# A change to a kernel

A Trainium2 kernel in raw Bass for eight cores. Each change is traced through the code before it is run; then its result is given, and at the end why.

## The inputs

From the reference program:

~~~python
D_MODEL = 1024
BATCH = 2
SEQ = 8192
DEPTH = 2
N_MIXERS = 2
CONV_WIDTH = 31
POOL_WINDOWS = (2, 4, 8, 16)
N_POOL_GROUPS = len(POOL_WINDOWS)
POOL_GROUP_DIM = D_MODEL // N_POOL_GROUPS
D_FF = ((8 * D_MODEL // 3 + 255) // 256) * 256
N_ADA = 6
EPS = 1e-6
N_CONV_LAYERS = (DEPTH + 1) // 2
N_POOL_LAYERS = DEPTH // 2
def setup_inputs(seed: int = 0) -> dict:
    key = jax.random.key(seed)
    ks = iter(jax.random.split(key, 32))
    D, F = D_MODEL, D_FF
    nrm = lambda shape, s: jax.random.normal(next(ks), shape, jnp.float32) * s
    return {
        "x": nrm((BATCH, SEQ, D), 1.0),
        "c": nrm((BATCH, D), 1.0),
        "ada_w": nrm((DEPTH, D, N_ADA * D), 0.5 * D ** -0.5),
        "ada_b": nrm((DEPTH, N_ADA * D), 0.01),
        "norm_mix_g": 1.0 + nrm((DEPTH, D), 0.02),
        "norm_ffn_g": 1.0 + nrm((DEPTH, D), 0.02),
        "conv_w1": nrm((N_CONV_LAYERS, D, 2 * D), D ** -0.5),
        "conv_b1": nrm((N_CONV_LAYERS, 2 * D), 0.01),
        "conv_wdw": nrm((N_CONV_LAYERS, CONV_WIDTH, D), CONV_WIDTH ** -0.5),
        "conv_bdw": nrm((N_CONV_LAYERS, D), 0.01),
        "conv_ln_g": 1.0 + nrm((N_CONV_LAYERS, D), 0.02),
        "conv_ln_b": nrm((N_CONV_LAYERS, D), 0.01),
        "conv_w2": nrm((N_CONV_LAYERS, D, D), D ** -0.5),
        "conv_b2": nrm((N_CONV_LAYERS, D), 0.01),
        "pool_w": nrm((N_POOL_LAYERS, N_POOL_GROUPS, POOL_GROUP_DIM, POOL_GROUP_DIM), POOL_GROUP_DIM ** -0.5),
        "pool_ls": 1.0 + nrm((N_POOL_LAYERS, D), 0.02),
        "ffn_w_gate": nrm((DEPTH, D, F), D ** -0.5),
        "ffn_w_up": nrm((DEPTH, D, F), D ** -0.5),
        "ffn_w_down": nrm((DEPTH, F, D), F ** -0.5),
        "final_g": 1.0 + nrm((D,), 0.02),
    }
~~~

## The kernel

This version passes the check below. Parts that the changes do not touch are left out, as marked.

~~~python
import numpy as np
import contextlib
import concourse.bass as bass
import concourse.mybir as mybir
from concourse.bass_utils import run_bass_kernel_spmd
F32 = mybir.dt.float32
BF16 = mybir.dt.bfloat16
U8 = mybir.dt.uint8
AF = mybir.ActivationFunctionType
ALU = mybir.AluOpType
DSIZE = {F32: 4, BF16: 2, U8: 1}
D = 1024
NCH = 8
# ... lines 14 to 16 left out
TOK = 2048
PH = 8
HB = 6
NB = HB + TOK // PH
NT = NB * PH
TB0 = [0, 54, 106, 158, 210]
TNB = [54, 52, 52, 52, 52]
NTL = len(TB0)
TILES = list(range(NTL))
SKIP = {"a1": 0, "a3": 4, "f0": 4, "pm": 4, "f1": 6, "fin": 6}
NG = 8
# ... lines 28 to 34 left out
ADA_BLK = 512
N_ADA_BLK = 6 * D // ADA_BLK
POOL_W = (2, 4, 8, 16)
QB = [12, 13, 13, 13, 13]
# ... lines 39 to 46 left out
class Ev:
    def __init__(self, sem, keys, step=1):
        self.sem = sem
        self.at = {k: step * (i + 1) for i, k in enumerate(keys)}
def blocks(k, j):
    lo = SKIP[k] if j == 0 else 0
    return TB0[j] + lo, TNB[j] - lo
def ncols(k, j):
    return PH * blocks(k, j)[1]
def spread(groups, steps):
    out, s = [], 0
    for g in range(groups):
        k = -(-(steps - s) // (groups - g))
# ... lines 60 to 66 stand in the diff
    for n, (t, lo, hi) in enumerate([(base, 0, 1)] + list(tracks)):
        w = [(PE_LEN if n == 0 else CHAIN_LEN).get(s[0], 0) for s in t]
        total, at = max(1, sum(w)), 0
        for s, v in zip(t, w):
            out.append((lo + (hi - lo) * (at + (v / 2 if n == 0 else 0)) / total, n, s))
            at += v
    return [s for _, _, s in sorted(out, key=lambda v: v[:2])]
def sq(k, j):
    return [("sq", k, j, c) for c in range(NCH)]
def norm(k, j):
    return [("st", k, j), ("rt", k, j), ("rc", k, j)] + [("sc", k, j, c) for c in range(NCH)]
# ... lines 78 to 84 left out
def ffn_unit(unit, before, k=None):
    dn = [("dn",) + before + (do,) for do in range(NCH)] if before else []
    dn = with_squares(dn, k, before[2]) if k else dn
    if not unit:
        return dn
    out = []
    for fi, share in enumerate(spread(PIECES[unit[1]][1], len(dn))):
# ... lines 92 to 109 stand in the diff
    after = {i: [] for i in range(len(base))}
    for c, at in enumerate(((1, 2), (3, 4), (5, 6), (8, 9), (10, 11), (13, 14), (18, 19))):
        for g in range(NG):
            after[at[g // 4]].append(("conv", c, g))
    for c, at in ((2, 3), (3, 5), (4, 7), (5, 10), (6, 12), (7, 15)):
        for q in range(4):
            after[at + q // 2].append(("cm", c, q))
# ... lines 117 to 132 stand in the diff
        if 2 <= k < NTL + 2:
            out += norm("f0", k - 2)[:2]
            tracks.append((norm("f0", k - 2)[2:], 0, 0.45))
        if k < NTL:
# ... lines 137 to 144 stand in the diff
            tracks.append(([("wt", 0, 2)], 0, 1))
        pw2 = with_squares([("pw2", k - 1, do) for do in range(NCH)], "f0", k - 1) if 1 <= k <= NTL else []
        u = ffn_unit(units[k - 3], units[k - 4] if k >= 4 else None) if k >= 3 else []
        base = weave(u, (pw2, 0.1, 1)) if u else pw2
        out += weave(base, *tracks) if base else [s for t in tracks for s in t[0]]
    before = units[-1]
# ... lines 151 to 164 left out
    for u, unit in enumerate(units):
        k = "pm" if before[:2] == (0, NP - 1) else None
        steps = ffn_unit(unit, before, k)
# ... lines 168 to 171 left out
        if 0 <= u - 3 < NTL:
            qs = [("q", u - 3, i, h) for i in range(-1 if u == 3 else 0, 4) for h in range(2)]
            mix = with_squares([("mix", u - 3, co) for co in range(NCH)], "f1", u - 3)
# ... lines 175 to 182 left out
        before = unit
# ... lines 184 to 199 left out
def build_nc():
    nc = bass.Bass("TRN2", target_bir_lowering=False)
    x_d = nc.dram_tensor("x", [128, NCH, NT], F32, kind="ExternalInput").ap()
    pv_d = nc.dram_tensor("pv", [128, NPV], F32, kind="ExternalInput").ap()
    adaw_d = nc.dram_tensor("adaw", [2, N_ADA_BLK, 128, NCH * ADA_BLK], F32, kind="ExternalInput").ap()
    w1_d = nc.dram_tensor("w1", [4, 128, NCH * 512], F32, kind="ExternalInput").ap()
    wv_d = nc.dram_tensor("wv", [128, NCH * TAP * PH], F32, kind="ExternalInput").ap()
    w2_d = nc.dram_tensor("w2", [128, NCH * D], F32, kind="ExternalInput").ap()
# ... lines 208 to 213 left out
    with contextlib.ExitStack() as st:
        SB_BYTES = 212480
        sb = st.enter_context(nc.sbuf_tensor("sb", [128, SB_BYTES], U8))
        ps = st.enter_context(nc.psum_tensor("ps", [128, 4096], F32))
        cur = [0]
        def carve(nbytes):
            a = cur[0]
            cur[0] = a + (nbytes + 63) // 64 * 64
            assert cur[0] <= SB_BYTES, ("SBUF overflow", cur[0])
            return a
        def view(off, shape, dt):
            n = int(np.prod(shape)) * DSIZE[dt]
            a = sb[:, off:off + n].bitcast(dt)
            if len(shape) == 2:
                a = a.rearrange("p (a b) -> p a b", a=shape[0])
            elif len(shape) == 3:
                a = a.rearrange("p (a b c) -> p a b c", a=shape[0], b=shape[1])
            return a
# ... lines 232 to 243 stand in the diff
        RS = [view(carve(NMAX * 4), [NMAX], F32) for _ in range(2)]
        TB = [view(carve(NMAX * 4), [NMAX], F32) for _ in range(2)]
        SG = [view(carve(NMAX * 4), [NMAX], F32) for _ in range(2)]
        SLOT = 3 * NCH * NF * 128 * 2
        SQ_BYTES = NCH * 416 * 2
        HA_off = carve(NCH * NT * 2)
        HA = view(HA_off, [NCH, NT], BF16)
        ADA4 = [view(HA_off + i * NCH * ADA_BLK * 2, [NCH, ADA_BLK], BF16) for i in range(4)]
# ... lines 252 to 258 stand in the diff
        CM = [view(CM_off + i * TAP * 256, [TAP, 16, PH], BF16) for i in range(2)]
        UP_off = CM_off + 2 * TAP * 256
        UP = [view(UP_off + i * NG * NB * 2, [NG, NB], BF16) for i in range(3)]
        SQ1 = view(UP_off + NG * NB * 2, [NCH, NMAX], BF16)
        assert UP_off + 3 * NG * NB * 2 <= R_off + 2 * SLOT + 320
        slot_off = [HA_off, R_off + SLOT, R_off]
        ring = []
        for b in slot_off:
            ring.append((view(b, [NCH, NF * 128], BF16),
                         view(b + NCH * NF * 128 * 2, [NCH, NF * 128], BF16),
                         view(b + 2 * NCH * NF * 128 * 2, [NF, D], BF16)))
        P_off = slot_off[1]
        PW = view(P_off, [4, 2, 256], BF16)
        BAND = view(P_off + 4096, [4, BANDC], BF16)
        Q = [view(P_off + 4096 + 3520 + i * D * 2, [D], BF16) for i in range(5)]
        SQP = view(P_off + 4096 + 3520 + 5 * D * 2, [NCH, 416], BF16)
        assert 4 * BANDC * 2 <= 3520 and 4096 + 3520 + 5 * D * 2 + SQ_BYTES <= SLOT
        ADA_off = carve(NCH * ADA_BLK * 2)
        ADA = view(ADA_off, [NCH, ADA_BLK], BF16)
        HM = view(ADA_off, [NCH, 416], BF16)
        Z_off = carve(2 * NF * 416 * 2)
        Z = [view(Z_off + i * NF * 416 * 2, [NF, 416], BF16) for i in range(2)]
        WV = view(Z_off, [NCH * TAP, PH], BF16)
        PSB = [ps[:, b * 512:(b + 1) * 512] for b in range(8)]
        def pv(name, i=0, n=1):
            return PVS[:, PV[name] + i: PV[name] + i + n]
        def mod_vec(L, v):
            return MOD[:, L, v * 8:(v + 1) * 8]
        def xv(k, j, c):
            t = X[:, c, PH * TB0[j]:PH * (TB0[j] + TNB[j])].rearrange("p (s b) -> p s b", s=PH)
            return t[:, :, TNB[j] - blocks(k, j)[1]:]
        def uv(k, j, c):
            b0, nb = blocks(k, j)
            return UV[:, c, :, b0:b0 + nb]
        ALL = order()
        def of(*kinds):
            return [s for s in ALL if s[0] in kinds]
        PAIR = of("pw1", "g")
# ... lines 297 to 307 stand in the diff
        for s in of("g"):
            if s[1:4] not in UNITS:
                UNITS.append(s[1:4])
        UNIT_I = {u: i for i, u in enumerate(UNITS)}
        RING = [(L, p) for L in (0, 1) for p in range(NP)]
        def sem(name):
            return st.enter_context(nc.semaphore(name))
        d_pv = sem("d_pv")
        d_x = [sem("d_x%d" % j) for j in TILES]
        d_ada4 = [sem("d_ada4_%d" % i) for i in range(4)]
        d_ada = sem("d_ada")
        d_wv = sem("d_wv")
        d_w1 = [sem("d_w1_%d" % i) for i in range(4)]
        d_w2 = [sem("d_w2_%d" % i) for i in range(2)]
        d_pw = sem("d_pw")
        d_up = [sem("d_up%d" % i) for i in range(3)]
        d_v = [sem("d_v%d" % i) for i in range(3)]
# ... lines 325 to 330 stand in the diff
        pe_u = Ev(sem("pe_u"), of("u"))
        pe_out = Ev(sem("pe_out"), OUT)
        pe_q = Ev(sem("pe_q"), of("q"))
        act_csil = Ev(sem("act_csil"), [0])
        act_sq = Ev(sem("act_sq"), of("sq"))
        act_mean = Ev(sem("act_mean"), TILES)
        act_rt = Ev(sem("act_rt"), of("rt"))
        act_tb = Ev(sem("act_tb"), TBS)
        act_sg = Ev(sem("act_sg"), PAIR)
        act_v = Ev(sem("act_v"), of("conv"))
        act_xb = Ev(sem("act_xb"), of("xb"))
# ... lines 342 to 347 stand in the diff
        dve_cen = Ev(sem("dve_cen"), of("ln"))
        dve_tb = Ev(sem("dve_tb"), TBS)
        dve_u = Ev(sem("dve_u"), of("pw1"))
        dve_mask = Ev(sem("dve_mask"), of("mask"))
        dve_cm = Ev(sem("dve_cm"), of("cm"))
        dve_x = Ev(sem("dve_x"), of("pw2", "dn", "mix"))
        dve_z = Ev(sem("dve_z"), of("u"))
        dve_y = Ev(sem("dve_y"), of("y"))
# ... lines 356 to 359 left out
        def sq_buf(k):
            return {"a1": SQ1, "a3": SQA, "pm": SQP}.get(k, SQF)
        def rs_buf(k):
# ... lines 363 to 368 stand in the diff
        def out_bank(s):
            return PSB[6 + OUT_I[s] % 2]
        def part(j, i):
# ... lines 372 to 383 left out
        with nc.Block() as block:
            @block.sync
            def _(e):
                def up_load(c):
                    e.wait_ge(dve_u.sem, dve_u.at["pw1", c, NTL - 1])
                    e.wait_ge(dve_mask.sem, dve_mask.at["mask", c])
                    if c == 0:
                        e.wait_ge(pe_stat.sem, pe_stat.at["st", "a1", NTL - 1])
                    if c >= 3:
                        e.wait_ge(d_v[c % 3], 16 * NG * (c // 3))
                    for g in range(NG):
                        e.dma_start(out=UP[c % 3][:, g, :],
                                    in_=UV[16 * g:16 * (g + 1), c].rearrange("p s b -> p (s b)")).then_inc(d_up[c % 3], 16)
                def v_store(c):
                    for g in range(NG):
                        e.wait_ge(act_v.sem, act_v.at["conv", c, g])
                        if g == 0:
                            e.wait_ge(d_up[c % 3], 16 * NG * (c // 3 + 1))
                        e.dma_start(out=UV[16 * g:16 * (g + 1), c, :, 4:NB], in_=UP[c % 3][:, g, 4:NB]).then_inc(d_v[c % 3], 16)
# ... lines 403 to 409 stand in the diff
                    e.dma_start(out=X[:, :, a:b], in_=x_d[:, :, a:b]).then_inc(d_x[j], 16)
                up_load(0)
                for c in range(1, NCH):
                    up_load(c)
                    v_store(c - 1)
                v_store(NCH - 1)
# ... lines 416 to 429 stand in the diff
                    L, b = divmod(i, N_ADA_BLK)
                    src = adaw_d[L, b].rearrange("p (k c) -> p k c", k=NCH)
                    if i < 4:
                        e.dma_start(out=ADA4[i], in_=src).then_inc(d_ada4[i], 16)
                        return
                    if i > 4:
# ... lines 436 to 446 stand in the diff
                    e.dma_start(out=W2[:, a * h:a * (h + 1), :],
                                in_=w2_d[:, a * h * D:a * (h + 1) * D].rearrange("p (k c) -> p k c", k=a)).then_inc(d_w2[h], 16)
                def weights(L, p):
# ... lines 450 to 453 left out
                    if r == 0:
                        e.wait_ge(pe_pw1.sem, pe_pw1.at["pw1", NCH - 1, NTL - 1])
                    elif r == 1:
                        for c in range(NCH - 3, NCH):
                            e.wait_ge(d_v[c % 3], 16 * NG * (c // 3 + 1))
                        e.wait_ge(pe_out.sem, pe_out.at["conv", NCH - 1, NG - 1])
                    elif r == 2:
                        e.wait_ge(pe_out.sem, pe_out.at["pw2", NTL - 1, NCH - 1])
                        e.wait_ge(pe_stat.sem, pe_stat.at["st", "a3", NTL - 1])
                    elif r == 7:
                        e.wait_ge(pe_out.sem, pe_out.at["mix", NTL - 1, NCH - 1])
                        e.wait_ge(pe_stat.sem, pe_stat.at["st", "pm", NTL - 1])
                    else:
                        e.wait_ge(pe_out.sem, pe_out.at[("dn",) + RING[r - 3] + (NTL - 1, NCH - 1)])
                    off = NCH * 128 * f0
                    e.dma_start(out=g[:, :, :nf * 128],
                                in_=wg_d[L, :, off:off + NCH * nf * 128].rearrange("p (k c) -> p k c", k=NCH)).then_inc(d_rg[0][s], 16)
                    e.dma_start(out=u[:, :, :nf * 128],
# ... lines 472 to 490 stand in the diff
                    elif s[0] == "w2":
                        w2(s[1])
                    elif s[0] == "wt":
                        weights(s[1], s[2])
                    elif s[0] == "pool":
                        e.wait_ge(pe_out.sem, pe_out.at["dn", 0, NP - 2, NTL - 1, NCH - 1])
# ... lines 497 to 499 left out
            def _(e):
# ... lines 501 to 516 left out
                def one_free(s):
                    i = ONE_I[s]
                    if i:
# ... lines 520 to 525 stand in the diff
                            e.wait_ge(dve_var.sem, dve_var.at[t[2], 1])
                def zero_free(s):
                    i = ZERO_I[s]
                    if i:
# ... lines 530 to 534 left out
                        else:
                            e.wait_ge(act_rt.sem, act_rt.at[("rt",) + t[1:]])
                def mods(s):
                    i = s[1]
                    if i < 4:
                        e.wait_ge(d_ada4[i], 16)
                        w = ADA4[i]
# ... lines 542 to 558 stand in the diff
                        for c in range(NCH):
                            e.wait_ge(act_sq.sem, act_sq.at["sq", k, j, c])
                            e.matmul(cols(PSB[0], n), ONESD, uv(k, j, c), start=c == 0, stop=c == NCH - 1)
                    bank = PSB[1] if k == "a3" else PSB[0]
                    for c in range(NCH):
                        e.wait_ge(act_sq.sem, act_sq.at["sq", k, j, c])
                        m = e.matmul(bank[:, :n], ONESD, sq_buf(k)[:, c, :n], start=c == 0, stop=c == NCH - 1)
                    m.then_inc(pe_stat.sem, 1)
                def pw1(s):
# ... lines 568 to 574 stand in the diff
                    pair_free(s)
# ... lines 576 to 582 stand in the diff
                        m = e.matmul(pg[:, :n], w[:, kc, 256 + jj * 128:256 + (jj + 1) * 128], HA[:, kc, a:a + n],
                                     start=kc == 0, stop=kc == NCH - 1)
                    m.then_inc(pe_pw1.sem, 1)
                def conv(s):
# ... lines 587 to 596 left out
                def pw2(s):
# ... lines 598 to 603 left out
                    for kc in range(NCH):
                        if do == 0:
                            e.wait_ge(act_tb.sem, act_tb.at["ln", j, kc])
# ... lines 607 to 609 left out
                def gate(s):
# ... lines 611 to 616 left out
                    for kc in range(NCH):
                        if p == 0 and fi == 0:
                            e.wait_ge(act_tb.sem, act_tb.at["sc", k, j, kc])
# ... lines 620 to 646 left out
                def q(s):
# ... lines 648 to 655 left out
                    for g in (2 * h, 2 * h + 1):
                        for kc in range(2):
                            if i <= 0:
                                e.wait_ge(act_tb.sem, act_tb.at["sc", "pm", j, 2 * g + kc])
# ... lines 660 to 662 left out
                def mix(s):
# ... lines 664 to 679 left out
                                     band_past(j, i, g).rearrange("p (s b) -> p s b", s=PH), start=False, stop=True)
                    m.then_inc(pe_out.sem, 1)
# ... lines 682 to 687 stand in the diff
                        pw1(s)
                    elif s[0] == "conv":
                        conv(s)
                    elif s[0] == "pw2":
                        pw2(s)
# ... lines 693 to 703 left out
            def _(e):
                def square(s):
                    _, k, j, c = s
                    n = ncols(k, j)
                    if c == 0:
# ... lines 709 to 712 left out
                        if k == "a1":
                            e.wait_ge(d_x[j], 16)
                        if k == "a3" and j == 0:
                            e.wait_ge(pe_out.sem, pe_out.at["conv", NCH - 1, NG - 1])
                        if k == "f0" and j == 0:
                            e.wait_ge(pe_pw1.sem, pe_pw1.at["pw1", NCH - 1, NTL - 1])
                        if k == "pm" and j == 0:
                            e.wait_ge(pe_out.sem, pe_out.at["dn", 0, NP - 2, NTL - 1, NCH - 1])
                    if k == "a3":
                        e.wait_ge(d_v[c % 3], 16 * NG * (c // 3 + 1))
                    if k == "f0":
                        e.wait_ge(dve_x.sem, dve_x.at["pw2", j, c])
                    if k == "pm":
                        e.wait_ge(dve_x.sem, dve_x.at["dn", 0, NP - 1, j, c])
                    if k == "f1":
                        e.wait_ge(dve_x.sem, dve_x.at["mix", j, c])
                    if k == "fin":
                        e.wait_ge(dve_x.sem, dve_x.at["dn", 1, NP - 1, j, c])
                    src = uv(k, j, c) if k == "a3" else xv(k, j, c)
                    e.activation(cols(sq_buf(k)[:, c], n), src, AF.Square).then_inc(act_sq.sem, 1)
                def root(s):
                    _, k, j = s
                    n = ncols(k, j)
                    rs = rs_buf(k)
                    same = [t for t in of("rt") if rs_buf(t[1]) is rs]
                    i = same.index(s)
                    e.wait_ge(pe_stat.sem, pe_stat.at["st", k, j])
                    if i:
# ... lines 741 to 746 stand in the diff
                        e.copy(MEAN[:, :n], PSB[0][:, :n]).then_inc(act_mean.sem, 1)
                        e.wait_ge(dve_var.sem, dve_var.at[j, 1])
                        e.activation(rs[:, :n], rs[:, :n], AF.Sqrt, bias=EPSB[:, 0:1]).then_inc(act_rt.sem, 1)
                    else:
                        e.activation(rs[:, :n], PSB[0][:, :n], AF.Sqrt, bias=EPSB[:, 0:1]).then_inc(act_rt.sem, 1)
                def normed(s):
# ... lines 753 to 765 stand in the diff
                        a = 0
                        if j == 0:
                            a = PH * 2
                            e.activation(cols(HM[:, c], a), src[:, :, 0:2], AF.Identity, bias=sh[:, c:c + 1],
                                         scale=gm[:, c:c + 1])
                            src = src[:, :, 2:]
                        src = src.rearrange("p s (i b) -> p s i b", i=4)
                        dst = HM[:, c, a:a + 4 * PH * QB[j]].rearrange("p (i s b) -> p s i b", i=4, s=PH)
                    e.activation(dst, src, AF.Identity, bias=sh[:, c:c + 1], scale=gm[:, c:c + 1]).then_inc(act_tb.sem, 1)
                def ln(s):
                    _, j, c = s
                    n = ncols("a3", j)
                    e.wait_ge(dve_tb.sem, dve_tb.at[s])
                    e.activation(uv("a3", j, c), cols(TB[TBS_I[s] % 2], n), AF.Silu, bias=pv("lnb", c),
                                 scale=pv("lng", c)).then_inc(act_tb.sem, 1)
# ... lines 781 to 789 left out
                def sigmoid(s):
                    _, oc, j = s
# ... lines 792 to 798 stand in the diff
                    e.wait_ge(pe_g.sem, pe_g.at[s])
                    e.activation(sg[:, :n], pair_banks(s)[0][:, :n], AF.Silu).then_inc(act_sg.sem, 1)
                def conv(s):
                    _, c, g = s
                    n = NB - 4
                    e.wait_ge(pe_out.sem, pe_out.at[s])
                    e.activation(UP[c % 3][:, g, 4:NB], out_bank(s)[:, :n], AF.Identity,
                                 bias=pv("bdw", c * NG + g)).then_inc(act_v.sem, 1)
                def x_bias(s):
# ... lines 808 to 814 stand in the diff
                    _, rows, buf = part(j, i)
                    e.wait_ge(pe_q.sem, pe_q.at[s])
                    if j:
                        e.wait_ge(pe_out.sem, pe_out.at["mix", j - 1, NCH - 1])
                    e.copy(buf[:rows, h * 512:(h + 1) * 512], PSB[1 - h][:rows, :]).then_inc(act_q.sem, 1)
                e.wait_ge(d_pv, 16)
                e.activation(CSIL, pv("c", 0, 8), AF.Silu).then_inc(act_csil.sem, 1)
                e.wait_ge(dve_const.sem, 3)
                for s in ALL:
                    if s[0] == "sq":
# ... lines 825 to 833 stand in the diff
                            e.wait_ge(dve_der.sem, dve_der.at[1, "gf"])
                        normed(s)
                    elif s[0] == "ln":
                        ln(s)
                    elif s[0] == "pw1":
# ... lines 839 to 848 left out
            def _(e):
                def mod(s):
                    L, b = divmod(s[1], N_ADA_BLK)
                    e.wait_ge(pe_mod.sem, pe_mod.at[s])
                    e.tensor_tensor(MOD[:, L, 4 * b:4 * b + 4], PSB[1][:, 0:4], pv("adab", L * 48 + 4 * b, 4),
# ... lines 854 to 862 stand in the diff
                        e.tensor_scalar(DER[:, L, 1, :], mod_vec(L, 2), 1.0, None, ALU.add).then_inc(dve_der.sem, 1)
                        e.wait_ge(dve_der.sem, dve_der.at[L, "gm"])
                        e.tensor_tensor(DER[:, L, 2, :], DER[:, L, 1, :], pv("b2" if L == 0 else "pls", 0, 8),
                                        ALU.mult).then_inc(dve_der.sem, 1)
                    elif which == "ffn":
                        e.scalar_tensor_tensor(DER[:, L, 3, :], mod_vec(L, 4), 1.0, pv("nfg", L * 8, 8), ALU.add,
# ... lines 869 to 874 stand in the diff
                    rs = rs_buf(k)
                    if k == "a3":
                        e.wait_ge(act_mean.sem, act_mean.at[j])
                        e.tensor_tensor(rs[:, :n], MEAN[:, :n], MEAN[:, :n], ALU.mult).then_inc(dve_var.sem, 1)
                        e.wait_ge(dve_var.sem, dve_var.at[j, 0])
                        e.tensor_tensor(rs[:, :n], PSB[1][:, :n], rs[:, :n], ALU.subtract).then_inc(dve_var.sem, 1)
                    e.wait_ge(act_rt.sem, act_rt.at[s])
                    e.reciprocal(rs[:, :n // 2], rs[:, :n // 2])
                def recip_rest(s):
# ... lines 884 to 886 left out
                    e.reciprocal(rs[:, n // 2:n], rs[:, n // 2:n]).then_inc(dve_rs.sem, 1)
                def tb_free(s):
                    i = TBS_I[s]
                    if i >= 2:
                        e.wait_ge(act_tb.sem, act_tb.at[TBS[i - 2]])
                    return TB[i % 2]
                def scaled(s):
                    _, k, j, c = s
                    n = ncols(k, j)
                    if c == 0:
# ... lines 897 to 902 stand in the diff
                    if c == 0:
                        e.wait_ge(dve_rs.sem, dve_rs.at["rc", "a3", j])
                    tb = tb_free(s)
                    e.tensor_tensor(cols(tb, n), uv("a3", j, c), cols(MEAN, n), ALU.subtract).then_inc(dve_cen.sem, 1)
                    e.wait_ge(dve_cen.sem, dve_cen.at[s])
                    e.tensor_tensor(tb[:, :n], tb[:, :n], rs_buf("a3")[:, :n], ALU.mult).then_inc(dve_tb.sem, 1)
                def glu(s):
# ... lines 910 to 916 stand in the diff
                    e.wait_ge(dve_u.sem, dve_u.at["pw1", c, 0])
                    e.tensor_scalar(UV[:, c, :, 0:HB], UV[:, c, :, 0:HB], pv("mask"), None, ALU.mult).then_inc(dve_mask.sem, 1)
                def conv_matrices(s):
# ... lines 920 to 923 left out
                    if c >= 2:
                        e.wait_ge(pe_out.sem, pe_out.at["conv", c - 2, NG - 1])
                    w = WV[:, c * TAP + q * n:c * TAP + (q + 1) * n, :]
                    e.tensor_tensor(CM[c % 2][:, q * n:(q + 1) * n],
                                    w.rearrange("p a (o r) -> p a o r", o=1).to_broadcast([128, n, 16, PH]),
                                    EQ.rearrange("p (o c r) -> p o c r", o=1, r=1).to_broadcast([128, n, 16, PH]),
                                    ALU.mult).then_inc(dve_cm.sem, 1)
                def product(s):
# ... lines 932 to 938 left out
                    e.wait_ge(act_sg.sem, act_sg.at[g])
                    e.tensor_tensor(z[:, fi, :n], pair_banks(s)[1][:, :n], SG[PAIR_I[g] % 2][:, :n],
                                    ALU.mult).then_inc(dve_z.sem, 1)
                def update(s, k, j, c, gate):
                    n = ncols(k, j)
                    e.wait_ge(pe_out.sem, pe_out.at[s])
                    e.scalar_tensor_tensor(xv(k, j, c), cols(out_bank(s), n), gate, xv(k, j, c), ALU.mult,
                                           ALU.add).then_inc(dve_x.sem, 1)
                def final(s):
                    _, j, c = s
                    n = ncols("fin", j)
                    if c == 0:
                        e.wait_ge(dve_rs.sem, dve_rs.at["rc", "fin", j])
                    e.wait_ge(act_sq.sem, act_sq.at["sq", "fin", j, c])
                    e.scalar_tensor_tensor(xv("fin", j, c), xv("fin", j, c), pv("fing", c), cols(RS[0], n), ALU.mult,
                                           ALU.mult).then_inc(dve_y.sem, 1)
                e.memset(ONESD, 1.0 / D).then_inc(dve_const.sem, 1)
                e.memset(EPSB, EPS).then_inc(dve_const.sem, 1)
                e.wait_ge(d_pv, 16)
                e.tensor_copy(EQ, pv("eq", 0, 16)).then_inc(dve_const.sem, 1)
                e.wait_ge(act_csil.sem, 1)
                e.tensor_copy(CACT, CSIL).then_inc(dve_const.sem, 1)
# ... lines 961 to 966 stand in the diff
                        recip(s)
# ... lines 968 to 974 stand in the diff
                        glu(s)
                    elif s[0] == "mask":
# ... lines 977 to 979 left out
                    elif s[0] == "pw2":
                        if s[2] == 0:
                            e.wait_ge(dve_der.sem, dve_der.at[0, "gm"])
# ... lines 983 to 986 left out
                    elif s[0] == "dn":
                        _, L, p, j, do = s
                        if j == 0 and do == 0 and p == 0:
                            e.wait_ge(dve_der.sem, dve_der.at[L, "gf"])
                        update(s, "f%d" % L, j, do, DER[:, L, 4, do:do + 1])
                    elif s[0] == "mix":
                        if s[2] == 0:
                            e.wait_ge(dve_der.sem, dve_der.at[1, "gm2"])
# ... lines 995 to 998 left out
def _chunked(v):
    v = np.asarray(v, np.float32)
    lead = v.shape[:-1]
    n = v.shape[-1] // 128
    return np.moveaxis(v.reshape(lead + (n, 128)), -1, 0)
# ... lines 1004 to 1019 left out
def prepare_inputs(x, c, ada_w, ada_b, norm_mix_g, norm_ffn_g, conv_w1, conv_b1, conv_wdw, conv_bdw,
# ... lines 1021 to 1024 left out
    B, S, _ = x.shape
# ... lines 1026 to 1029 left out
    w1 = np.asarray(conv_w1[0], f)
# ... lines 1031 to 1052 left out
        return np.concatenate(parts, axis=1)
# ... lines 1054 to 1071 left out
    for core in range(n_cores):
# ... lines 1073 to 1084 left out
        def put(name, arr):
            arr = np.asarray(arr, f).reshape(128, -1)
            pvv[:, PV[name]:PV[name] + arr.shape[1]] = arr
        put("c", _chunked(np.asarray(c, f)[b]))
# ... lines 1089 to 1095 stand in the diff
        put("b2", _chunked(np.asarray(conv_b2[0], f)))
        put("pls", _chunked(np.asarray(pool_ls[0], f)))
        put("fing", _chunked(np.asarray(final_g, f)))
        put("eq", eq)
        pvv[:, PV["mask"]] = 0.0 if k == 0 else 1.0
        in_maps.append({"x": xl, "pv": pvv, "adaw": adaw, "w1": w1l, "wv": wv, "w2": w2l, "wg": wgl, "wu": wul,
# ... lines 1102 to 1113 left out
    for core, r in enumerate(results):
# ... lines 1115 to 1119 left out
def kernel(**inputs):
    x = inputs["x"]
    B, S, _ = x.shape
# ... lines 1123 to 1127 left out
~~~

## The check

Each version is built for the chip and then run in the instruction-level simulator with its race detector on. The run must end, and the outputs must be finite and agree with the reference within bounds. A version can fail by a data race, a semaphore race, a deadlock, NaN or inf, wrong values, a read of memory that it has not written, or a refusal by the build. The simulator fills memory that was never written with NaN and refuses most reads of bytes that still belong to an earlier tile.

## Change 1, to the kernel above

~~~diff
--- before.py
+++ after.py
@@ -60,7 +60,7 @@
         out.append(list(range(s, s + k)))
         s += k
     return out
-PE_LEN = {"mods": 5, "st": 8, "pw1": 16, "conv": 3, "pw2": 8, "g": 8, "u": 8, "dn": 4, "q": 3, "mix": 5}
+PE_LEN = {"mods": 5, "bw": 5, "st": 8, "pw1": 16, "conv": 3, "pw2": 8, "g": 8, "u": 8, "dn": 4, "q": 3, "mix": 5}
 CHAIN_LEN = {"st": 0, "rt": 32, "rc": 8, "sc": 5, "ln": 7, "q": 9, "mix": 8, "sq": 3, "xb": 3, "y": 4, "mods": 6}
 def weave(base, *tracks):
     out = []
@@ -92,18 +92,19 @@
         out += [("g",) + unit + (fi,), ("u",) + unit + (fi,)] + [dn[i] for i in share]
     return out
 def first_order():
-    out = [("mods", 0)] + sq("a1", 0) + [("mods", 1), ("st", "a1", 0), ("rt", "a1", 0), ("rc", "a1", 0), ("mods", 2), ("mods", 3),
-                                         ("der", 0, "mix")] + [("sc", "a1", 0, c) for c in range(NCH)]
+    out = sq("a1", 0) + [("st", "a1", 0), ("rt", "a1", 0), ("rc", "a1", 0), ("mods", 2), ("mods", 3), ("der", 0, "mix")]
+    out += [("sc", "a1", 0, c) for c in range(NCH)]
     for j in TILES:
         steps = [("pw1", oc, j) for oc in range(4)]
         for oc in range(4 if j == 0 else 0):
             steps.insert(2 * oc + 1, ("mask", oc))
-        if j + 1 < NTL:
+        if j == 0:
+            nxt = sq("a1", 1) + norm("a1", 1)
+            steps = [("mods", 0), ("mods", 1), ("der", 0, "sh"), ("bw", 0)] + steps[:4] + [("bw", 1)] + steps[4:]
+            out += steps[:8] + nxt[:9] + steps[8:11] + nxt[9:11] + steps[11:] + nxt[11:]
+        elif j + 1 < NTL:
             nxt = sq("a1", j + 1) + norm("a1", j + 1)
-            if j == 0:
-                out += steps[:4] + nxt[:9] + steps[4:6] + nxt[9:11] + steps[6:] + nxt[11:]
-            else:
-                out += nxt[:8] + steps[:1] + nxt[8:11] + steps[1:2] + nxt[11:14] + steps[2:3] + nxt[14:17] + steps[3:] + nxt[17:]
+            out += nxt[:8] + steps[:1] + nxt[8:11] + steps[1:2] + nxt[11:14] + steps[2:3] + nxt[14:17] + steps[3:] + nxt[17:]
         else:
             out += steps
     base = [(oc, j) for oc in range(4, NCH) for j in TILES]
@@ -117,16 +118,16 @@
     for i in range(4, 9):
         after[1 + 4 * (i - 4)] += [("mods", i), ("ada", i + 1)]
     after[5].append(("der", 0, "gm"))
-    after[11].append(("w2", 0))
     for i, t in enumerate([("xb", j, c) for j in TILES for c in range(NCH)]):
         after[8 + i // 4].append(t)
     out += [("cm", c, q) for c in range(2) for q in range(4)]
     for i, (oc, j) in enumerate(base):
+        out += [("bw", oc // 2)] if j == 0 and oc % 2 == 0 else []
         out += [("pw1", oc, j)] + ([("mask", oc)] if j == 0 else []) + after[i]
     return out + [("conv", NCH - 1, g) for g in range(NG)]
 def order():
     out = first_order()
-    out += sq("a3", 0) + [("mods", 9), ("der", 0, "ffn"), ("w2", 1), ("wt", 0, 0), ("ada", 10)]
+    out += sq("a3", 0) + [("mods", 9), ("der", 0, "ffn"), ("ada", 10), ("w2", 1), ("wt", 0, 0)]
     units = [(0, 0, j) for j in TILES]
     for k in range(NTL + 3):
         tracks = []
@@ -137,8 +138,9 @@
             tracks.append((lnorm(k), 0.3 if k > 1 else 0, 0.95))
         if k + 1 < NTL:
             tracks.append((sq("a3", k + 1), 0.6, 1))
-        if k in (1, 2):
-            out += [("mods", 9 + k), ("ada", 10 + k)] + ([("der", 0, "gf")] if k == 2 else [])
+        if k in (2, 4):
+            n = 9 + k // 2
+            out += [("mods", n), ("ada", n + 1)] + ([("der", 0, "gf")] if k == 4 else [])
         if k == 4:
             tracks.append(([("wt", 0, 1)], 0, 1))
         if k == NTL + 1:
@@ -232,12 +234,15 @@
         def cols(buf, n):
             return buf[:, :n].rearrange("p (s b) -> p s b", s=PH)
         X = view(carve(NCH * NT * 4), [NCH, NT], F32)
-        UV = view(carve(NCH * NT * 2), [NCH, PH, NB], BF16)
+        UV_off = carve(NCH * NT * 2)
+        UV = view(UV_off, [NCH, PH, NB], BF16)
         PVS = view(carve(NPV * 4), [NPV], F32)
         MOD = view(carve(2 * 48 * 4), [2, 48], F32)
         DER = view(carve(2 * 6 * 8 * 4), [2, 6, 8], F32)
         CACT = view(carve(8 * 2), [8], BF16)
         CSIL = view(carve(8 * 4), [8], F32)
+        SHB = view(carve(8 * 2), [8], BF16)
+        B1E = view(carve(16 * 4), [16], F32)
         EQ = view(carve(16 * 2), [16], BF16)
         ONESD = view(carve(128 * 2), [128], BF16)
         EPSB = view(carve(4), [1], F32)
@@ -252,7 +257,8 @@
         SQF = view(HA_off + SLOT, [NCH, 416], BF16)
         MEAN = view(HA_off + SLOT + SQ_BYTES, [416], F32)
         R_off = carve(2 * SLOT + 320)
-        W1 = [view(R_off + i * NCH * 512 * 2, [NCH, 512], BF16) for i in range(2)]
+        W1_off = [R_off, R_off + NCH * 512 * 2, UV_off + 6 * NT * 2, R_off + NCH * 512 * 2]
+        W1 = [view(o, [NCH, 512], BF16) for o in W1_off]
         W2 = view(R_off, [NCH, D], BF16)
         SQA = view(R_off + NCH * D * 2, [NCH, 416], BF16)
         CM_off = R_off + NCH * D * 2
@@ -297,11 +303,11 @@
         PAIR_I = {s: i for i, s in enumerate(PAIR)}
         OUT = of("conv", "pw2", "dn", "mix")
         OUT_I = {s: i for i, s in enumerate(OUT)}
-        ONE = [s for s in ALL if s[0] == "mods" or s[:2] == ("st", "a3") or s[0] == "q" and s[3] == 0]
+        ONE = [s for s in ALL if s[0] in ("mods", "bw") or s[:2] == ("st", "a3") or s[0] == "q" and s[3] == 0]
         ONE_I = {s: i for i, s in enumerate(ONE)}
         ZERO = [s for s in ALL if s[0] == "st" or s[0] == "q" and s[3] == 1]
         ZERO_I = {s: i for i, s in enumerate(ZERO)}
-        TBS = of("sc", "ln")
+        TBS = [s for s in of("sc", "ln") if s[1] != "a1"]
         TBS_I = {s: i for i, s in enumerate(TBS)}
         STS = of("st")
         UNITS = []
@@ -325,6 +331,7 @@
         d_rg = [[sem("d_r%s%d" % (k, i)) for i in range(3)] for k in "gud"]
         d_y = sem("d_y")
         pe_mod = Ev(sem("pe_mod"), of("mods"))
+        pe_bw = Ev(sem("pe_bw"), of("bw"))
         pe_stat = Ev(sem("pe_stat"), STS)
         pe_pw1 = Ev(sem("pe_pw1"), of("pw1"))
         pe_g = Ev(sem("pe_g"), of("g"))
@@ -342,6 +349,8 @@
         act_q = Ev(sem("act_q"), of("q"))
         dve_const = Ev(sem("dve_const"), range(4))
         dve_mod = Ev(sem("dve_mod"), of("mods"))
+        dve_b1 = Ev(sem("dve_b1"), of("bw"))
+        dve_h = Ev(sem("dve_h"), [s for s in of("sc") if s[1] == "a1"])
         dve_der = Ev(sem("dve_der"), [(L, w) for _, L, k in of("der") for w in ((k, "gm2") if k == "gm" else (k,))])
         dve_var = Ev(sem("dve_var"), [(j, i) for j in TILES for i in range(2)])
         dve_rs = Ev(sem("dve_rs"), of("rc"))
@@ -363,6 +372,8 @@
             return RS[1] if k in ("a3", "pm") else RS[0]
         def last_use(k, j):
             return {"a3": ("ln", j, NCH - 1), "fin": ("y", j, NCH - 1)}.get(k, ("sc", k, j, NCH - 1))
+        def b1_col(oc, gate):
+            return B1E[:, 4 * (oc // 2) + 2 * gate + oc % 2:][:, :1]
         def pair_banks(s):
             i = PAIR_I[("g",) + s[1:] if s[0] == "u" else s] % 2
             return PSB[2 + 2 * i], PSB[3 + 2 * i]
@@ -403,7 +414,7 @@
                 e.dma_start(out=PVS, in_=pv_d).then_inc(d_pv, 16)
                 for j in TILES:
                     if j == 1:
-                        e.wait_ge(d_ada4[3], 16)
+                        e.wait_ge(d_ada4[1], 16)
                     if j in (2, 3):
                         e.wait_ge(d_w1[j - 2], 16)
                     a, b = PH * TB0[j], PH * (TB0[j] + TNB[j])
@@ -416,14 +427,15 @@
                 for j in TILES:
                     b0, nb = blocks("fin", j)
                     a = PH * (b0 - HB)
-                    e.wait_ge(dve_y.sem, dve_y.at["y", j, NCH - 1])
-                    if j == 0:
+                    if j in (0, NTL - 1):
                         for c in range(NCH):
+                            e.wait_ge(dve_y.sem, dve_y.at["y", j, c])
                             e.dma_start(out=y_d[:, c, a:a + PH * nb].rearrange("p (s b) -> p s b", s=PH),
                                         in_=xv("fin", j, c)).then_inc(d_y, 16)
                     else:
+                        e.wait_ge(dve_y.sem, dve_y.at["y", j, NCH - 1])
                         e.dma_start(out=y_d[:, :, a:a + PH * nb], in_=X[:, :, PH * b0:PH * (b0 + nb)]).then_inc(d_y, 16)
-                e.wait_ge(d_y, 16 * (NTL - 1 + NCH))
+                e.wait_ge(d_y, 16 * (NTL - 2 + 2 * NCH))
             @block.gpsimd
             def _(e):
                 def ada(i):
@@ -436,11 +448,11 @@
                         e.wait_ge(pe_mod.sem, pe_mod.at["mods", i - 1])
                     e.dma_start(out=ADA, in_=src).then_inc(d_ada, 16)
                 def w1(b):
-                    if b >= 2:
-                        e.wait_ge(pe_pw1.sem, pe_pw1.at["pw1", 2 * b - 3, NTL - 1])
-                    e.dma_start(out=W1[b % 2], in_=w1_d[b].rearrange("p (k c) -> p k c", k=NCH)).then_inc(d_w1[b], 16)
+                    if b == 3:
+                        e.wait_ge(pe_pw1.sem, pe_pw1.at["pw1", 3, NTL - 1])
+                    e.dma_start(out=W1[b], in_=w1_d[b].rearrange("p (k c) -> p k c", k=NCH)).then_inc(d_w1[b], 16)
                 def w2(h):
-                    e.wait_ge(pe_pw1.sem, pe_pw1.at["pw1", 5 + 2 * h, NTL - 1])
+                    e.wait_ge(pe_pw1.sem, pe_pw1.at["pw1", 7 if h else 1, NTL - 1])
                     if h == 1:
                         e.wait_ge(d_v[(NCH - 1) % 3], 16 * NG * ((NCH - 1) // 3 + 1))
                     a = NCH // 2
@@ -472,19 +484,20 @@
                                 in_=wu_d[L, :, off:off + NCH * nf * 128].rearrange("p (k c) -> p k c", k=NCH)).then_inc(d_rg[1][s], 16)
                     e.dma_start(out=d[:, :nf, :],
                                 in_=wd_d[L, :, f0 * D:(f0 + nf) * D].rearrange("p (f c) -> p f c", f=nf)).then_inc(d_rg[2][s], 16)
+                ada(2)
+                ada(3)
+                e.wait_ge(d_x[0], 16)
+                w1(0)
                 ada(0)
                 ada(1)
-                e.wait_ge(d_x[0], 16)
-                ada(2)
-                ada(3)
-                w1(0)
                 e.wait_ge(d_x[1], 16)
                 w1(1)
                 e.wait_ge(d_x[NTL - 1], 16)
                 e.dma_start(out=WV, in_=wv_d.rearrange("p (a r) -> p a r", r=PH)).then_inc(d_wv, 16)
+                w1(2)
                 ada(4)
-                w1(2)
                 w1(3)
+                w2(0)
                 for s in ALL:
                     if s[0] == "ada":
                         ada(s[1])
@@ -520,6 +533,8 @@
                         t = ONE[i - 1]
                         if t[0] == "mods":
                             e.wait_ge(dve_mod.sem, dve_mod.at[t])
+                        elif t[0] == "bw":
+                            e.wait_ge(dve_b1.sem, dve_b1.at[t])
                         elif t[0] == "q":
                             e.wait_ge(act_q.sem, act_q.at[t])
                         else:
@@ -542,17 +557,27 @@
                     else:
                         e.wait_ge(d_ada, 16 * (i - 3))
                         w = ADA
-                    if i == 0:
-                        e.wait_ge(dve_const.sem, 4)
                     one_free(s)
                     for jj in range(4):
                         for kc in range(NCH):
                             m = e.matmul(PSB[1][:, jj:jj + 1], w[:, kc, jj * 128:(jj + 1) * 128],
                                          CACT[:, kc:kc + 1], start=kc == 0, stop=kc == NCH - 1)
                     m.then_inc(pe_mod.sem, 1)
+                def shift_bias(s):
+                    b = s[1]
+                    e.wait_ge(d_w1[b], 16)
+                    e.wait_ge(dve_der.sem, dve_der.at[0, "sh"])
+                    one_free(s)
+                    for jj in range(4):
+                        for kc in range(NCH):
+                            m = e.matmul(PSB[1][:, jj:jj + 1], W1[b][:, kc, jj * 128:(jj + 1) * 128], SHB[:, kc:kc + 1],
+                                         start=kc == 0, stop=kc == NCH - 1)
+                    m.then_inc(pe_bw.sem, 1)
                 def stat(s):
                     _, k, j = s
                     n = ncols(k, j)
+                    if (k, j) == ("a1", 0):
+                        e.wait_ge(dve_const.sem, 4)
                     zero_free(s)
                     if k == "a3":
                         one_free(s)
@@ -568,7 +593,7 @@
                     _, oc, j = s
                     n = ncols("a1", j)
                     a = PH * TB0[j]
-                    w = W1[oc // 2 % 2]
+                    w = W1[oc // 2]
                     jj = oc % 2
                     if j == 0:
                         e.wait_ge(d_w1[oc // 2], 16)
@@ -576,7 +601,7 @@
                     pa, pg = pair_banks(s)
                     for kc in range(NCH):
                         if oc == 0:
-                            e.wait_ge(act_tb.sem, act_tb.at["sc", "a1", j, kc])
+                            e.wait_ge(dve_h.sem, dve_h.at["sc", "a1", j, kc])
                         e.matmul(pa[:, :n], w[:, kc, jj * 128:(jj + 1) * 128], HA[:, kc, a:a + n],
                                  start=kc == 0, stop=kc == NCH - 1)
                     for kc in range(NCH):
@@ -682,6 +707,8 @@
                 for s in ALL:
                     if s[0] == "mods":
                         mods(s)
+                    elif s[0] == "bw":
+                        shift_bias(s)
                     elif s[0] == "st":
                         stat(s)
                     elif s[0] == "pw1":
@@ -741,6 +768,8 @@
                         t = last_use(*same[i - 1][1:])
                         if t[0] == "y":
                             e.wait_ge(dve_y.sem, dve_y.at[t])
+                        elif t[1] == "a1":
+                            e.wait_ge(dve_h.sem, dve_h.at[t])
                         else:
                             e.wait_ge(dve_tb.sem, dve_tb.at[t])
                     if k == "a3":
@@ -753,13 +782,12 @@
                     _, k, j, c = s
                     n = ncols(k, j)
                     L = 1 if k in ("pm", "f1") else 0
-                    mix = k in ("a1", "pm")
+                    mix = k == "pm"
                     gm = DER[:, L, 0 if mix else 3, :]
                     sh = mod_vec(L, 0 if mix else 3)
                     e.wait_ge(dve_tb.sem, dve_tb.at[s])
-                    a = PH * TB0[j]
                     src = cols(TB[TBS_I[s] % 2], n)
-                    dst = cols(HA[:, c, a:a + n], n) if k == "a1" else uv(k, j, c)
+                    dst = uv(k, j, c)
                     if k == "pm":
                         if c == 0 and j:
                             e.wait_ge(pe_q.sem, pe_q.at["q", j - 1, 3, 1])
@@ -792,7 +820,9 @@
                     n = ncols("a1", j)
                     sg = sg_free(s)
                     e.wait_ge(pe_pw1.sem, pe_pw1.at[s])
-                    e.activation(sg[:, :n], pair_banks(s)[1][:, :n], AF.Sigmoid, bias=pv("b1", 8 + oc)).then_inc(act_sg.sem, 1)
+                    if j == 0 and oc % 2 == 0:
+                        e.wait_ge(dve_b1.sem, dve_b1.at["bw", oc // 2])
+                    e.activation(sg[:, :n], pair_banks(s)[1][:, :n], AF.Sigmoid, bias=b1_col(oc, 1)).then_inc(act_sg.sem, 1)
                 def gate(s):
                     n = ncols("f%d" % s[1], s[3])
                     sg = sg_free(s)
@@ -808,7 +838,7 @@
                     _, j, c = s
                     if (j, c) == (0, 0):
                         e.wait_ge(dve_der.sem, dve_der.at[0, "gm2"])
-                    e.wait_ge(dve_tb.sem, dve_tb.at["sc", "a1", j, c])
+                    e.wait_ge(dve_h.sem, dve_h.at["sc", "a1", j, c])
                     e.activation(xv("f0", j, c), xv("f0", j, c), AF.Identity, bias=DER[:, 0, 2, c:c + 1]).then_inc(act_xb.sem, 1)
                 def q(s):
                     _, j, i, h = s
@@ -825,9 +855,7 @@
                         square(s)
                     elif s[0] == "rt":
                         root(s)
-                    elif s[0] == "sc":
-                        if s == ("sc", "a1", 0, 0):
-                            e.wait_ge(dve_der.sem, dve_der.at[0, "mix"])
+                    elif s[0] == "sc" and s in TBS_I:
                         if s == ("sc", "f0", 0, 0):
                             e.wait_ge(dve_der.sem, dve_der.at[0, "ffn"])
                         if s == ("sc", "pm", 0, 0):
@@ -854,9 +882,11 @@
                                     ALU.add).then_inc(dve_mod.sem, 1)
                 def derive(s):
                     _, L, which = s
-                    b = {"mix": 3, "gm": 5, "ffn": 9, "gf": 11}[which]
+                    b = {"sh": 1, "mix": 3, "gm": 5, "ffn": 9, "gf": 11}[which]
                     e.wait_ge(dve_mod.sem, dve_mod.at["mods", L * N_ADA_BLK + b])
-                    if which == "mix":
+                    if which == "sh":
+                        e.tensor_copy(SHB, mod_vec(0, 0)).then_inc(dve_der.sem, 1)
+                    elif which == "mix":
                         e.scalar_tensor_tensor(DER[:, L, 0, :], mod_vec(L, 1), 1.0, pv("nmg", L * 8, 8), ALU.add,
                                                ALU.mult).then_inc(dve_der.sem, 1)
                     elif which == "gm":
@@ -869,6 +899,10 @@
                                                ALU.mult).then_inc(dve_der.sem, 1)
                     else:
                         e.tensor_scalar(DER[:, L, 4, :], mod_vec(L, 5), 1.0, None, ALU.add).then_inc(dve_der.sem, 1)
+                def bias(s):
+                    b = s[1]
+                    e.wait_ge(pe_bw.sem, pe_bw.at[s])
+                    e.tensor_tensor(B1E[:, 4 * b:4 * b + 4], PSB[1][:, 0:4], pv("b1", 4 * b, 4), ALU.add).then_inc(dve_b1.sem, 1)
                 def recip(s):
                     _, k, j = s
                     n = ncols(k, j)
@@ -897,6 +931,16 @@
                         e.wait_ge(dve_rs.sem, dve_rs.at["rc", k, j])
                     tb = tb_free(s)
                     e.tensor_tensor(cols(tb, n), xv(k, j, c), cols(rs_buf(k), n), ALU.mult).then_inc(dve_tb.sem, 1)
+                def modulated(s):
+                    _, k, j, c = s
+                    n = ncols(k, j)
+                    a = PH * TB0[j]
+                    if c == 0:
+                        e.wait_ge(dve_rs.sem, dve_rs.at["rc", k, j])
+                        if j == 0:
+                            e.wait_ge(dve_der.sem, dve_der.at[0, "mix"])
+                    e.scalar_tensor_tensor(cols(HA[:, c, a:a + n], n), xv(k, j, c), DER[:, 0, 0, c:c + 1], cols(rs_buf(k), n),
+                                           ALU.mult, ALU.mult).then_inc(dve_h.sem, 1)
                 def ln(s):
                     _, j, c = s
                     n = ncols("a3", j)
@@ -910,7 +954,7 @@
                     _, oc, j = s
                     n = ncols("a1", j)
                     e.wait_ge(act_sg.sem, act_sg.at[s])
-                    e.scalar_tensor_tensor(uv("a1", j, oc), cols(pair_banks(s)[0], n), pv("b1", oc),
+                    e.scalar_tensor_tensor(uv("a1", j, oc), cols(pair_banks(s)[0], n), b1_col(oc, 0),
                                            cols(SG[PAIR_I[s] % 2], n), ALU.add, ALU.mult).then_inc(dve_u.sem, 1)
                 def mask(s):
                     c = s[1]
@@ -961,6 +1005,8 @@
                 for s in ALL:
                     if s[0] == "mods":
                         mod(s)
+                    elif s[0] == "bw":
+                        bias(s)
                     elif s[0] == "der":
                         derive(s)
                     elif s[0] == "rt":
@@ -968,7 +1014,7 @@
                     elif s[0] == "rc":
                         recip_rest(s)
                     elif s[0] == "sc":
-                        scaled(s)
+                        scaled(s) if s in TBS_I else modulated(s)
                     elif s[0] == "ln":
                         ln(s)
                     elif s[0] == "pw1":
@@ -1089,7 +1135,8 @@
         put("adab", _chunked(np.asarray(ada_b, f)))
         put("nmg", _chunked(np.asarray(norm_mix_g, f)))
         put("nfg", _chunked(np.asarray(norm_ffn_g, f)))
-        put("b1", _chunked(np.asarray(conv_b1[0], f)))
+        b1 = _chunked(np.asarray(conv_b1[0], f)).reshape(128, 2, NCH // 2, 2)
+        put("b1", b1.transpose(0, 2, 1, 3))
         put("bdw", bdw)
         put("lng", _chunked(np.asarray(conv_ln_g[0], f)))
         put("lnb", _chunked(np.asarray(conv_ln_b[0], f)))
~~~

### Trace

1. The diff, in order.
 - `PE_LEN` gains `bw`.
 - `first_order` moves `mods` 0 and 1 behind the first tile's `sc` steps and adds `("der", 0, "sh")` and `("bw", b)`.
 - `("w2", 0)` leaves the list. `mods` 10 and 11 move to k = 2 and 4.
 - `SHB` and `B1E` are carved. `W1` becomes four views, W1[2] inside UV chunks 6 and 7.
 - `ONE` gains `bw`; `TBS` drops the a1 `sc` steps. New semaphores are `pe_bw`, `dve_b1` and `dve_h`.
 - sync: tile 1 waits on `d_ada4[1]`; the last tile is stored per chunk.
 - gpsimd: ada(2), ada(3), w1(0), ada(0), ada(1), w1(1), then WV, w1(2), ada(4), w1(3), w2(0).
 - PE: `shift_bias` on PSB[1]; the `dve_const` wait moves to the first `stat`; `pw1` waits on `dve_h`.
 - ACT: `root`, `sigmoid` and `x_bias` get new waits and bias columns; `normed` loses a1.
 - DVE: `derive("sh")`, `bias` and `modulated`, which writes HA directly. The host reorders `b1`.

2. W1[2] in UV. NB = 262, so NT = 2096; chunks 6 and 7 span 2 * 4192 = 8384 bytes, and W1[2] needs 8 * 512 * 2 = 8192. It serves oc 4 and 5. Can `glu` for oc 6 overwrite it too early? That write waits for `act_sg`, which waits for `pe_pw1` of oc 6. The Trainium skill's tensor-engine page states that matmuls start and complete in program order, so oc 5 has been read by then. The base list runs all oc 5 tiles before oc 6. This closes.

3. The other W1 slots. W1[3] shares W1[1]'s bytes, and `w1(3)` waits for `["pw1", 3, NTL - 1]`, the last reader of W1[1]; `bw` 1 is earlier on PE. W2 half 0 covers R_off to R_off+8192, which is W1[0]; `w2(0)` waits for oc 1 on the last tile, after `bw` 0. Half 1 covers W1[3] and waits for oc 7. All four are ordered.

4. The DMA total for y. Tiles 0 and 4 issue 8 each and three tiles one each: 19 = NTL - 2 + 2 * NCH = 5 - 2 + 16. The count agrees.

5. PSB[1] and the bias. `bw` follows `mods` through `one_free`, which now waits on `dve_b1` for a `bw` predecessor. `bias` writes `B1E[:, 4b:4b+4]` from PSB[1] and `pv("b1", 4b, 4)`. For oc = 5 the gate column is 4*2 + 2 + 1 = 11; the host order (pair, half, index) puts gate chunk 5 at 4*2 + 2*1 + 1 = 11. The matmul columns jj = 0..3 are two value then two gate columns, as `pw1` reads them (offset 256 for the gate). `glu` reads `B1E` on DVE after `act_sg`, whose ACT step waited on `dve_b1`. This is consistent.

6. `derive("sh")` copies MOD columns 0..7 after `dve_mod.at["mods", 1]`. With the new order 2, 3, 0, 1 that value is 4, so blocks 0 and 1 are both in. `"mix"` waits for `mods` 3, value 2, and reads columns 8..15, which are blocks 2 and 3. The values agree.

7. `mods` 11 at k = 4 precedes `("der", 0, "gf")`, and the first `dn` of unit 0 is emitted in that same k = 4 pass, after it. `ada(11)` waits for `mods` 10. No cycle shows here.

8. The HA buffer before tile 0. `ADA4 = [view(HA_off + i * NCH * ADA_BLK * 2, ...)]` is unchanged, so ADA4[0] is HA bytes 0..8191 and ADA4[1] is 8192..16383. `modulated` writes `HA[:, c, a:a + n]`. For j = 0, a = 0, n = 8 * 54 = 432, so chunk c takes bytes c*4192 to c*4192 + 863:
 - c = 0: 0..863 and c = 1: 4192..5055, both in ADA4[0];
 - c = 2: 8384..9247 and c = 3: 12576..13439, both in ADA4[1];
 - c = 4, 5 fall in ADA4[2] and c = 6, 7 in ADA4[3].

 Question: are all four blocks consumed before these writes? Before the change, `normed` wrote HA only after `der mix`, which needed `mods` 3, the last of 0..3 in order. Now the list reads `rc`, `mods` 2, `mods` 3, `der mix`, then `("sc", "a1", 0, 0..7)`, and only then `steps[:8]`, which begins `("mods", 0), ("mods", 1)`.

9. The waits of `modulated` at j = 0, c = 0 are `dve_rs.at["rc", "a1", 0]` and `dve_der.at[0, "mix"]`. The second needs `dve_mod` value 2, hence `pe_mod` value 2, hence `d_ada4[2]` and `d_ada4[3]`. That protects c = 4..7 only. Nothing there reaches `d_ada4[0]`, `d_ada4[1]` or the PE reads of `mods` 0 and 1.

10. The other side: `ada(0)` is issued on gpsimd after `e.wait_ge(d_x[0], 16)` and `w1(0)`, and carries no wait on DVE; `if i < 4` returns right after the DMA. `mods` 0 waits for `d_ada4[0]` and `one_free`, whose predecessor is `mods` 3 through `dve_mod`. That does not order it against `dve_h` either. So the DMA write to HA bytes 0..8191, the PE read of them, and the DVE write of 0..863 have no order between them.

11. Could later waits rescue it? `pw1` at oc 0 waits on `dve_h`, but it stands after `mods` 0 and 1 on PE. sync's `d_ada4[1]` wait gates only x tile 1. On DVE, `mod(0)` comes after the `sc` steps, so no DVE wait on `mods` 0 can precede the writes. If the DMA lands last, the normalised tile is replaced by weights; if it lands first, the shift projection reads activations.

12. Forecast: the `W1[2]` overlap, the bias columns and the counts close. Tile 0's `modulated` writes collide with ADA4[0] and ADA4[1] on every schedule with no semaphore between them. The race detector should report this unordered access before the end values are compared; wrong values would be the consequence behind it.

Verdict before the run: it fails with a data race (chance of passing: 4 in 100).

### Result

The version failed with a data race.

~~~text
RaceCondition: Single-core race (core 0)
WRITE(sb) without proper synchronization with prior op WRITE(sb) that updates d_ada4_0 to 16, but this WRITE only waited on d_ada4_0 >= 0. The prior op is SDMA packets on SWDGE queue 0 (qPoolDynamic) engines 0,1,2,3,4,5,6,7,8,9,10,11,12,13,14,15 (#3 on engine 0).
Prior Instruction I-322 :  PL DMACopy out=[dt.bfloat16@sb_set+56768:[[106240, 128], [1, 4096]]] in=[dt.float32@adaw_set:[[4096, 128], [1, 4096]]] queue=qPoolDynamic mode=Copy oob_is_err=True cce_op=AluOpType.bypass single_packet=False ant_dge_precooked=False  update:S[d_ada4_0]+=16
Current Instruction I-12529 : DVE TensorScalarPtr out=[dt.bfloat16@sb_set+56768:[[106240, 128], [1, 432]]] in=[dt.float32@sb_set:[[53120, 128], [1, 432]], dt.float32@sb_set+25536:[[53120, 128], [1, 1]], dt.float32@sb_set+25792:[[53120, 128], [1, 432]]] op0=AluOpType.mult reverse0=False op1=AluOpType.mult reverse1=False apply_transpose=False is_tensor_scalar_addr=False is_scalar_tensor_tensor=True is_tensor_tensor_scan=False negate_second_output=False  update:S[dve_h]++1
~~~

## Trying a fix

Steps 8 to 10 found this. I-322 is `ada(0)` filling `ADA4[0]` and updating `d_ada4_0`; I-12529 is `modulated` for tile 0, chunk 0, 432 columns, at the same offset 56768. A repair must give blocks 0 and 1 bytes that stay free until `mods` 0 and 1; the `CM` area does.

~~~diff
--- before.py
+++ after.py
@@ -254,5 +254,4 @@
         HA_off = carve(NCH * NT * 2)
         HA = view(HA_off, [NCH, NT], BF16)
-        ADA4 = [view(HA_off + i * NCH * ADA_BLK * 2, [NCH, ADA_BLK], BF16) for i in range(4)]
         SQF = view(HA_off + SLOT, [NCH, 416], BF16)
         MEAN = view(HA_off + SLOT + SQ_BYTES, [416], F32)
@@ -263,4 +262,7 @@
         SQA = view(R_off + NCH * D * 2, [NCH, 416], BF16)
         CM_off = R_off + NCH * D * 2
+        assert 2 * NCH * ADA_BLK * 2 <= 2 * TAP * 256
+        ADA4_off = [CM_off, CM_off + NCH * ADA_BLK * 2, HA_off + 2 * NCH * ADA_BLK * 2, HA_off + 3 * NCH * ADA_BLK * 2]
+        ADA4 = [view(o, [NCH, ADA_BLK], BF16) for o in ADA4_off]
         CM = [view(CM_off + i * TAP * 256, [TAP, 16, PH], BF16) for i in range(2)]
         UP_off = CM_off + 2 * TAP * 256
~~~

`ADA4[0]` and `ADA4[1]` leave HA, so tile 0's chunks 0 to 3 meet no block, and chunks 4 to 7 stay behind `der mix`. The first `cm` write follows `mod(0)` and `mod(1)` on DVE, hence the PE reads and both DMAs. The blocks need 16384 bytes; `TAP` is likely 40, giving 20480, and the assert guards this. `SQ1` lies beyond. Carved space is unchanged; a second fault hidden by the first is the main risk. Chance of passing: 84 in 100.

The patched version passed the check.

The run confirms that the patch cures the fault: blocks 0 and 1 no longer lie in HA. It was not run on a chip. It adds no wait and gives up no part of the change. Other bytes for the blocks are not the only repair, as "must" suggests: with `mods` 0 and 1 listed ahead of the first `sc` step, as before the change, `mod(0)` and `mod(1)` on DVE would order the writes too, but that takes back this part of the reordering. `TAP` as "likely 40" was a guess at a left-out line; the build proves only, through the new assert, that `TAP` is at least 32. The printed lines show no further place to mend.

## Why change 1 failed

The deciding rule is that the ordering a kernel author has for a DMA's data is the completion semaphore, which is on the Trainium skill's DMA page; a write over that data also has to follow its last reader. In the kernel before the change, `normed` waited for `der mix`, which came after `mods` 0 to 3 in order, so every staged block had landed and been read before HA was written. A chip would be exposed to corrupted activations or weights too (not run).

The trace in hindsight. The forecast was right, by the right cause. Steps 8 to 10 decided it: the byte ranges, the waits of `modulated`, and the missing link to `d_ada4[0]`.

Three clauses are false. Step 10 says that the DMA write, the PE read and the DVE write "have no order between them", yet `mods` 0 waits for `d_ada4[0]`, so the DMA write and the PE read are ordered; only the DVE write is unordered against both. Step 11 says that sync's `d_ada4[1]` wait "gates only x tile 1"; it stands in sync's in-order loop and holds the loads of tiles 2 to 4 as well, though it still does not protect tile 0. Step 11 also says "if it lands first, the shift projection reads activations"; that holds only if the DVE write also precedes the PE read of `mods` 0. If the load and the read both come first, nothing is spoiled.

The other recounts hold: NT = 2096, 19 stores for y, bias column 11, `dve_mod` values 4 and 2. The patched version keeps the `W1[2]` overlap of step 2, so its pass supports that closure in the simulator only.

To carry over. When a change moves the consumers of staged weights behind a step that writes the buffer they are staged in, list which staged blocks that writer's waits actually reach, and compare byte ranges with the blocks they do not.
